# A change to a kernel

A Trainium2 kernel in Tile. Each change is traced through the code before it is run; then its result is given, and at the end why.

## The inputs

From the reference program:

~~~python
D_MODEL = 1024
BATCH = 1
SEQ = 512
DEPTH = 1
D_FF = 2816
A_WIDTH = 512
A_GROUPS = 8
A_GROUP_DIM = A_WIDTH // A_GROUPS
CHUNK = 128
B_HEADS = 8
B_QK_DIM = 64
B_V_DIM = 2 * B_QK_DIM
B_WIDTH = B_HEADS * B_V_DIM
ROPE_THETA = 500000.0
ROT_DIM = B_QK_DIM // 4
Q_BLOCK = 128
NORM_EPS = 1e-6
LN_EPS = 1e-5
COL_SIZES = (D_MODEL, D_MODEL, 2 * A_WIDTH,
             B_HEADS * 2 * B_QK_DIM, B_HEADS * 2 * B_QK_DIM, B_WIDTH)
IN_COLS = sum(COL_SIZES)
COL_SPLITS = tuple(int(c) for c in np.cumsum(COL_SIZES)[:-1])
_first_inputs = first_inputs
_narrow_inputs = first_inputs
D_SSM = 512
SSM_GROUP = 16
N_SSM_GROUPS = D_SSM // SSM_GROUP
SSM_STATE = 64
D_ATTN = D_MODEL - D_SSM
HEAD_DIM = 64
N_Q_HEADS = D_ATTN // HEAD_DIM
N_KV_HEADS = 2
Q_PER_KV = N_Q_HEADS // N_KV_HEADS
KV_DIM = N_KV_HEADS * HEAD_DIM
D_IN = D_SSM + D_ATTN + 2 * KV_DIM
WINDOW = 128
BLOCK = 128
N_BUCKETS = 32
MAX_DISTANCE = 128
CONV_WIDTH = 3
N_MOD = 6
EPS = 1e-6
NEG_INF = -1e30
def setup_inputs(seed=0):
    out = dict(first_inputs(seed))
    for name, value in second_inputs(seed + 1).items():
        if name != "x":
            out[name + "_2"] = value
    return out
def setup_inputs(seed=0):
    import zlib
    import numpy as np
    out = dict(_drawn_inputs(seed))
    spreads = {}
    factors = {'a_ln_gain': 4.415,
     'a_ln_bias': 4.485,
     'b_lambda_q1': 53.12,
     'norm1_w_2': 4.799,
     'lam_re_2': 64.0,
     'lam_im_2': 38.496,
     'log_dt_2': 45.56,
     'ssm_b_re_2': 48.976,
     'ssm_b_im_2': 52.64,
     'ssm_c_re_2': 53.52,
     'ssm_c_im_2': 51.296,
     'b_glu_2': 8.0,
     'q_norm_w_2': 8.0,
     'k_norm_w_2': 8.0,
     'sinks_2': 189.535,
     'out_norm_ssm_2': 6.604,
     'out_norm_attn_2': 6.439,
     'norm2_w_2': 4.353,
     'conv_b_2': 8.0}
    for name, (base, spread) in spreads.items():
        noise = np.random.default_rng([zlib.crc32(name.encode()), seed]).standard_normal(out[name].shape)
        drawn = base * np.exp(spread * noise) if base else spread * noise
        out[name] = jnp.asarray(drawn.astype(out[name].dtype))
    for name, factor in factors.items():
        out[name] = (out[name] * factor).astype(out[name].dtype)
    return out
~~~

## The kernel

This version passes the check below. Parts that the changes do not touch are left out, as marked.

~~~python
import math
from collections import deque
from contextlib import ExitStack
import numpy as np
import concourse.bass as bass
import concourse.tile as tile
from concourse import mybir
from concourse._compat import with_exitstack
from concourse.masks import make_identity
F32 = mybir.dt.float32
F32R = mybir.dt.float32r
I32 = mybir.dt.int32
AF = mybir.ActivationFunctionType
ALU = mybir.AluOpType
AX = mybir.AxisListType
PSUM = bass.MemoryType.PSUM
DRAM = bass.MemoryType.DRAM
P = 128
S = 512
D = 1024
DFF = 2816
NFF = DFF // P
EPS = 1e-6
LN_EPS = 1e-5
NEG = -1e30
PI_LO = 3.1415925
# ... lines 27 to 29 left out
MAGIC = 12582912.0
LAM_INIT = 0.8 - 0.6 * math.exp(-0.3 * 0)
NSLOT = 70
def t5_runs():
    n = np.arange(128)
    large = 16 + (np.log(np.maximum(n, 1) / 16) / math.log(128 / 16) * 16).astype(np.int32)
    bucket = np.where(n < 16, n, np.minimum(large, 31))
    runs, start = [], 0
    for i in range(1, 129):
        if i == 128 or bucket[i] != bucket[start]:
            runs.append((int(bucket[start]), start, i))
            start = i
    return runs
@with_exitstack
def hybrid_blocks_kernel(ctx: ExitStack, tc: tile.TileContext, A: dict, out: bass.AP, dbg=None):
    nc = tc.nc
    A = {k: (v[0] if v.shape[0] == 1 and len(v.shape) > 1 else v) for k, v in A.items()}
    out = out[0]
    ctx.enter_context(tc.manual_schedule())
    cp = ctx.enter_context(tc.tile_pool(name="consts", bufs=1))
    apool = ctx.enter_context(tc.tile_pool(name="acts", bufs=NSLOT))
    rp = ctx.enter_context(tc.tile_pool(name="raw", bufs=3))
    wp = ctx.enter_context(tc.tile_pool(name="split", bufs=3))
    sp = ctx.enter_context(tc.tile_pool(name="small", bufs=40))
    pp = ctx.enter_context(tc.tile_pool(name="psum", bufs=8, space=PSUM))
    dp = ctx.enter_context(tc.tile_pool(name="scratch", bufs=1, space=DRAM))
    V, SC, G, T = nc.vector, nc.scalar, nc.gpsimd, nc.tensor
    count = [0]
    def nm(s):
        count[0] += 1
        return f"{s}_{count[0]}"
    def slot(d=F32):
        n = nm("a")
        return apool.tile([P, 512], d, tag="a", name=n)
    def small(w=16):
        n = nm("s")
        return sp.tile([P, 16], F32, tag="s", name=n)[:, :w]
    def ps():
        n = nm("ps")
        return pp.tile([P, 512], F32, tag="mm", name=n)
    def const(shape, name, d=F32):
        return cp.tile(shape, d, tag=name, name=name)
    def dram(shape, name):
        return dp.tile(shape, F32, tag=name, name=name)
    def f32(t):
        return t.bitcast(F32)
    def dump(name, t):
        if dbg is not None and name in dbg:
            nc.sync.dma_start(dbg[name], t)
    class Stream:
        def __init__(s):
            s.raws, s.units = [], []
            s.left, s.tiles = [], {}
            s.nraw = s.nsplit = s.ntaken = s.live = 0
            s.ready = {}
            s.rest = deque()
        def raw(s, src, shape):
            s.raws.append((src, shape))
            s.left.append(0)
            return len(s.raws) - 1
        def unit(s, rid, view=None, fn=None, also=None):
            s.units.append((rid, view, fn, also))
            s.left[rid] += 1
        def pump(s, most=3):
            while s.nraw < len(s.raws) and s.live < most:
                src, (a, b) = s.raws[s.nraw]
                n = nm("raw")
                t = rp.tile([P, 2048], F32, tag="raw", name=n)
# ... lines 98 to 106 left out
        def split(s):
# ... lines 108 to 115 left out
            else:
# ... lines 117 to 119 left out
                hi = wp.tile([P, 1024], F32R, tag="hi", name=n + "h")
                lo = wp.tile([P, 1024], F32R, tag="lo", name=n + "l")
# ... lines 122 to 131 left out
                def rest():
                    for q, h, l in parts:
                        V.tensor_tensor(l, q, f32(h), ALU.subtract)
                    if also:
                        also(raw)
                    s.used(rid)
# ... lines 138 to 142 left out
        def used(s, rid):
            s.left[rid] -= 1
            if s.left[rid] == 0:
                s.live -= 1
                del s.tiles[rid]
            s.pump()
        def finish(s):
            while s.rest:
                s.rest.popleft()()
        def ahead(s, n=2):
            s.finish()
            while s.nsplit < len(s.units):
                have = sum(1 for i in range(s.ntaken, s.nsplit) if s.units[i][2] is None)
                if have >= n:
                    break
                s.split()
        def take(s, keep=2):
            while s.units[s.ntaken][2] is not None:
                if s.ntaken >= s.nsplit:
                    s.split()
                s.ntaken += 1
            if s.ntaken >= s.nsplit:
                s.split()
            s.finish()
            w = s.ready.pop(s.ntaken)
            s.ntaken += 1
            s.ahead(keep)
            return w
    ws = Stream()
    def kview(w, r0, nk, c0, nc_):
        return w[r0 : r0 + nk * P, c0 : c0 + nc_].rearrange("(k p) c -> p k c", p=P)
    def add_cols(w, c0, ncols, also=None):
        for c in range(c0, c0 + ncols, 256):
            r = ws.raw(kview(w, 0, 8, c, 256), (8, 256))
            for j in range(2):
                ws.unit(r, lambda t, j=j: t[:, :, j * P : (j + 1) * P],
                        also=also and not j and (lambda t, i=(c - c0) // 256: also(t, i)))
    def add_slab(w, c0, ncols=512, r0=0, nk=8, kpu=2, also=None):
        kpr = 2048 // ncols
        for k in range(0, nk, kpr):
            n = min(kpr, nk - k)
            r = ws.raw(kview(w, r0 + k * P, n, c0, ncols), (n, ncols))
            for j in range(0, n, kpu):
                ws.unit(r, lambda t, j=j: t[:, j : j + kpu, :], also=also and (lambda t, k=k, j=j: also(t[:, j : j + kpu], k + j)))
    def mixed_rows(w, c0, nc_):
        v = w[0:512, c0 : c0 + nc_].rearrange("(a j g h) c -> a g j h c", a=2, j=8, g=2)
        return [v[f // 2, f % 2] for f in range(4)]
    def add_half(w, r0, mixed=False, most=4):
        for c in range(0, 1024, 512):
            r = ws.raw(mixed_rows(w, c, 512) if mixed else kview(w, r0, 4, c, 512), (4, 512))
            for j in range(2):
                add = lambda r=r, j=j: ws.unit(r, lambda t: t[:, :, j * 256 : (j + 1) * 256])
                if most > c // 256 + j:
                    add()
        return add
    def add_glu(w):
        r = ws.raw(mixed_rows(w, 0, 512), (4, 512))
        for a in range(2):
            ws.unit(r, lambda t, a=a: [t[:, :, 256 * a : 256 * a + 256].rearrange("p k (j g h) -> p g k j h", j=8, g=2)[:, g] for g in range(2)])
# ... lines 202 to 220 left out
    def add_mod(it):
        cg, k = it
        r = ws.raw(A["w_mod_2"][k * P : (k + 1) * P, cg * 2048 : (cg + 1) * 2048].rearrange("p (a b) -> p a b", b=512), (4, 512))
        ws.unit(r, fn=lambda t, cg=cg, k=k: mod_step(t, cg, k))
    def add_down(w, fillers=()):
        fillers = deque(fillers)
        for r_ in range(2):
            for k in range(0, NFF, 4):
                n = min(4, NFF - k)
                r = ws.raw(kview(w, k * P, n, r_ * 512, 512), (n, 512))
                for j in range(0, n, 2):
                    ws.unit(r, lambda t, j=j: t[:, j : j + 2, :])
                if fillers:
                    add_mod(fillers.popleft())
        assert not fillers
# ... lines 236 to 259 left out
    def tick(n=1):
        ws.finish()
        for _ in range(n):
            while sides:
                try:
                    next(sides[0])
                    break
                except StopIteration:
                    sides.popleft()
    def drain():
        while sides:
            tick()
# ... lines 272 to 302 left out
        def columns():
            cols = const([P, n], name)
            p = ps()
            T.transpose(p[:, :n], rows[:n, :P], ident[:n, :n])
            V.tensor_copy(cols, p[:, :n])
            C.update({key: cols[:, at[key] : at[key] + r] for key, _, r, _ in specs})
        return columns
    def rows_of(name):
        a = A[name]
        if len(a.shape) == 1:
            return a.rearrange("(r p) -> r p", p=P)
        return a
    C = {}
    xin = {}
    def load_x(c, eng=nc.sync):
        for t in range(0, 4, 2):
            xin[c, t] = slot()
            eng.dma_start(xin[c, t].rearrange("p (t c) -> p t c", t=2),
                          A["x"][t * P : (t + 2) * P, c * 256 : c * 256 + 256].rearrange("(t p) c -> p t c", p=P))
# ... lines 322 to 329 left out
    def warm_up(n):
        for _ in range(n):
            T.transpose(idle[:, :P], ident, ident)
# ... lines 333 to 338 left out
    def mm(p, a, b, first, last):
        T.matmul(p, a, b, start=first, stop=last)
    def mmw(p, wh, wl, xh_, xl_, first, last):
        mm(p, wh, xh_, first, False)
        mm(p, wh, xl_, False, False)
        mm(p, wl, xh_, False, last)
    def mmx(p, xh_, xl_, wh, wl, first, last):
        mm(p, xh_, wh, first, False)
        mm(p, xh_, wl, False, False)
        mm(p, xl_, wh, False, last)
    waiting = deque()
    def later(fn):
        waiting.append(fn)
        while len(waiting) > 1:
            waiting.popleft()()
    def flush():
        while waiting:
            waiting.popleft()()
    def sumsq(m, src, scale=1.0, before=None, eng=None):
        q = slot()
        if m == 0:
            st["acc"] = q
        acc = st["acc"]
        SC.activation(q, src, AF.Square, scale=scale)
        def rest():
            if before is not None:
                before()
            if m:
                (eng or V).tensor_tensor(acc, acc, q, ALU.add)
        later(rest)
    def new_x(m, gain, src, to, scale=1.0, eng=None):
        h, l = slot(F32R), slot(F32R)
        SC.activation(h, src, AF.Copy, scale=gain)
        to[0][m], to[1][m] = h, l
        sumsq(m, src, scale, lambda: V.scalar_tensor_tensor(l, src, gain, f32(h), ALU.mult, ALU.subtract), eng)
    def split_act(src, eng=V):
        h, l = slot(F32R), slot(F32R)
        SC.activation(h, src, AF.Copy)
        eng.tensor_tensor(l, src, f32(h), ALU.subtract)
        return h, l
    def steps(*fns):
        def gen():
            for f in fns:
                f()
                yield
        sides.append(gen())
    def nop():
        pass
    def warm_sqrt():
        t = small(1)
        SC.activation(t, eps_t[:, 0:1], AF.Sqrt)
# ... lines 390 to 403 left out
    def norm_rows(rc):
        q, r = ps(), slot()
        for t in range(4):
            T.transpose(q[:, t * P : (t + 1) * P], rc[:, t : t + 1].broadcast_to([P, P]), ident)
        SC.copy(r, q)
        return r
    def rsqrt_small(dst, src, scale, which=0):
        SC.activation(dst, src, AF.Sqrt, bias=eps_t[:, which : which + 1], scale=scale)
        V.reciprocal(dst, dst)
    def interleaved(pa, pb, wa, wb, hook, after=False):
# ... lines 414 to 514 left out
        def __init__(s, hid):
            s.hid, s.parts = hid, {}
        def start(s):
            s.ahead(0, 0, 2)
        def ahead(s, rnd, k, n):
            for _ in range(n):
                if k >= NFF:
                    rnd, k = rnd + 1, 0
                if rnd < 2 and (rnd, k) not in s.parts:
                    s.parts[rnd, k] = split_act(s.hid[k])
                k += 1
# ... lines 526 to 553 left out
        def begin():
            if ticks > 1:
                yield
            st["rc"] = norm_begin()
            yield
        def gate_up(i, pg, pu):
            if i == 0:
                held.append((pg, pu))
                sides.appendleft(begin())
                return
            if i == 1:
                st["r"] = norm_rows(st["rc"])
            held.append((pg, pu))
            while held:
                gate_up_1(*held.pop(0))
        def gate_up_1(pg, pu):
            r = st["r"]
            g, u = slot(), slot()
            V.tensor_tensor(g, pg, r, ALU.mult)
            SC.activation(g, g, AF.Silu)
            V.tensor_tensor(u, pu, r, ALU.mult)
            V.tensor_tensor(u, u, g, ALU.mult)
            hid.append(u)
        down = Down(hid)
        pair_layer(NFF, gate_up, ticks, down.start, mid=mid)
        def done(rnd, t, p):
            m = 4 * rnd + t
            if m == 4:
                warm_sqrt()
            n = slot()
            V.scalar_tensor_tensor(n, p, 0.5, x[m], ALU.mult, ALU.add)
            x[m] = n
            if True:
                new_x(m, C[next_gain][:, m : m + 1], n, (xh, xl))
            if m == 7:
                flush()
        down_layer(down, False, done)
    def reduce_angle(a, tmp):
        V.tensor_scalar(tmp, a, 1.0 / (2 * math.pi), MAGIC, ALU.mult, ALU.add)
        V.tensor_scalar(tmp, tmp, MAGIC, None, ALU.subtract)
        for c in (TWO_PI_1, TWO_PI_2, TWO_PI_3):
            V.scalar_tensor_tensor(a, tmp, -c, a, ALU.mult, ALU.add)
        V.tensor_scalar(a, a, PI_LO, -PI_LO, ALU.min, ALU.max)
    def sin_cos(sin, cos, a):
        SC.activation(sin, a, AF.Sin)
        SC.activation(cos, a, AF.Abs)
        SC.activation(cos, cos, AF.Sin, scale=-1.0, bias=halfpi)
    E = {}
# ... lines 602 to 749 left out
    def cmul(dr, di, ar, ai, br, bi, t, e=V):
        e.tensor_tensor(dr, ar, br, ALU.mult)
        e.tensor_tensor(t, ai, bi, ALU.mult)
        e.tensor_tensor(dr, dr, t, ALU.subtract)
        e.tensor_tensor(di, ar, bi, ALU.mult)
        e.tensor_tensor(t, ai, br, ALU.mult)
        e.tensor_tensor(di, di, t, ALU.add)
# ... lines 757 to 890 left out
                    def bc(a):
                        return a[:, jx].unsqueeze(2).broadcast_to([P, 16, 8])
                    def vc(a):
                        return a[:, jx].unsqueeze(1).broadcast_to([P, 16, 8])
# ... lines 895 to 904 left out
                def cc_(a):
                    return a[:, jx].unsqueeze(1).broadcast_to([P, 9, 16])
                def pc_(a):
                    return a[:, jx].unsqueeze(2).broadcast_to([P, 9, 16])
# ... lines 909 to 960 left out
    def mod_cols(cg, acc, c0):
        p, t = ps(), small(4)
        for i in range(4):
            T.transpose(p[:, i * P : (i + 1) * P], acc[c0 // 4][:, i * P : (i + 1) * P], ident)
        c = 16 * cg + c0
        V.tensor_reduce(t, p.rearrange("p (i k) -> p i k", k=P), AX.X, ALU.add)
        V.tensor_tensor(modT[:, c : c + 4], t, C["bm"][:, c : c + 4], ALU.add)
        if c == 36:
            E["scale2"] = mod_scale("scale2", 32, "norm2_w_2")
    def mod_scale(name, c, key):
        m = const([P, 8], name)
        V.tensor_scalar(m, modT[:, c : c + 8], 1.0, None, ALU.add)
        V.tensor_tensor(m, m, C[key], ALU.mult)
        return m
# ... lines 975 to 1011 left out
    def mod_rows(i):
        q = ps()
        mm(q, ones, E["g2raw"][i], True, True)
        E["g2"][i] = E["g2b"][i]
        V.tensor_tensor(E["g2"][i], q, E["g2b"][i], ALU.add)
    xp = {}
    def x_in(m):
        p = xp[m] = ps()
        for t in range(4):
            T.transpose(p[:, t * P : (t + 1) * P], xin[m // 2, t // 2 * 2][:, (t % 2) * 256 + (m % 2) * P : (t % 2) * 256 + (m % 2 + 1) * P], ident)
        gain = C["ffn1_norm"][:, m : m + 1]
        xh[m], xl[m] = slot(F32R), slot(F32R)
        SC.activation(xh[m], p, AF.Copy, scale=gain)
        V.scalar_tensor_tensor(xl[m], p, gain, f32(xh[m]), ALU.mult, ALU.subtract)
    def x_square(m):
        sumsq(m, xp[m], eng=G)
        x[m] = slot()
        V.tensor_copy(x[m], xp.pop(m))
        flush()
# ... lines 1031 to 1034 left out
        if 2 <= k < 6:
            x_in(k + 2)
        if k >= 2:
            x_square(k - 2)
        if k == 6:
            ws.ahead(1)
            ws.finish()
        if k == 7:
            x_square(6)
            x_square(7)
            next(sides[0])
    x_in(0)
    x_in(1)
    warm_up(10)
    ws.split()
    ws.finish()
    ws.split()
    sides.append(prep_cols())
    others = [g() for g in (prep_bias, prep_gmlp, prep_rope, prep_s5)]
    sides.extend(others)
    ffn("mix_norm", 2, beside_x)
    drain()
    uT = []
    held = []
    def done_u(i, p):
        held.append(p)
        if i == 0:
            return
        if i == 1:
            st["rc"] = norm_begin()
            return
        if i == 2:
            st["r"] = norm_rows(st["rc"])
        while held:
            u = slot()
            V.tensor_tensor(u, held.pop(0), st["r"], ALU.mult)
            SC.activation(u, u, AF.Gelu)
            uT.append(u)
    cols_layer(4, done_u, xh, xl)
    r, rc = st["r"], st["rc"]
    vt = []
    mv = const([P, 4, 2], "lnmv")
    def done_v(t, p):
        v = slot()
        SC.activation(v, p, AF.Gelu, scale=rc[:, t : t + 1])
        s = small(6)
        V.bn_stats(s, v)
        V.bn_aggr(mv[:, t], s)
        vt.append(v)
    slab_layer(done_v)
    yah, yal = [None] * 4, [None] * 4
    def gmlp_gen():
        rs = const([P, 4], "lnrs")
        rsqrt_small(rs, mv[:, :, 1], 1.0, 1)
        lng, lnb = E["ln"]
        for i, v in enumerate(vt):
            V.tensor_scalar(v, v, mv[:, i, 0:1], rs[:, i : i + 1], ALU.subtract, ALU.mult)
            V.tensor_tensor(v, v, lng, ALU.mult)
            V.tensor_tensor(v, v, lnb, ALU.add)
            yield
        yield
        for f in range(4):
            p = ps()
            for c in range(4):
                for g2 in range(2):
                    g = 2 * f + g2
                    mm(p[g2 * 64 : g2 * 64 + 64, c * P : (c + 1) * P], vt[c][:, g * 64 : g * 64 + 64],
                       E["wst"][g // 4][:, (g % 4) * P : (g % 4 + 1) * P], True, True)
            y = slot()
            V.tensor_tensor(y.rearrange("p (c t) -> p c t", t=P), p.rearrange("p (c t) -> p c t", t=P),
                            E["bs"][:, f].unsqueeze(1).broadcast_to([P, 4, P]), ALU.add)
            V.tensor_tensor(y, y, uT[f], ALU.mult)
            yah[f], yal[f] = split_act(y)
            yield
    sides.append(gmlp_gen())
    qT, kT, vh = [None] * 8, [None] * 8, [None] * 8
    def qk_slab(which, half):
        zs = []
        ssq = const([P, 4, 8], nm("qkss"))
        tcs, tss = E["rope" + which]
        def done(t, p):
            z, q = slot(), slot()
            SC.activation(z, p, AF.Copy, scale=rc[:, t : t + 1])
            SC.activation(q, z, AF.Square)
            later(lambda: V.tensor_reduce(ssq[:, t], q.rearrange("p (h d) -> p h d", d=64), AX.X, ALU.add))
            zs.append(z)
        def rope(t):
            z3 = zs[t].rearrange("p (h d) -> p h d", d=64)
            V.tensor_tensor(z3, z3, ssq[:, t].unsqueeze(2).broadcast_to([P, 8, 64]), ALU.mult)
            sc = slot()
            s3 = sc[:, 0:256].rearrange("p (a h d) -> p a h d", a=2, d=16)
            tcb = tcs[:, t].unsqueeze(1).broadcast_to([P, 8, 16])
            V.tensor_tensor(s3[:, 0], z3[:, :, 0:16], tcb, ALU.mult)
            V.tensor_tensor(s3[:, 1, :, 0:8], z3[:, :, 8:16], tss[:, t, 0:8].unsqueeze(1).broadcast_to([P, 8, 8]), ALU.mult)
            V.tensor_tensor(s3[:, 1, :, 8:16], z3[:, :, 0:8], tss[:, t, 8:16].unsqueeze(1).broadcast_to([P, 8, 8]), ALU.mult)
            V.tensor_tensor(z3[:, :, 0:16], s3[:, 0], s3[:, 1], ALU.add)
        def trans():
            dst = qT if which == "q" else kT
            col = E["gv"][:, 0:1] if which == "q" else E["gv"][:, 1:2]
            f = ssq.rearrange("p t h -> p (t h)")
            rsqrt_small(f, f, 1.0 / 64)
            yield
            for t in range(4):
                rope(t)
                if t % 2:
                    yield
            yield
            pt = [ps() for _ in range(4)]
            for t in range(4):
                for h in range(4):
                    T.transpose(pt[h][:, t * P : (t + 1) * P], zs[t][:, h * P : (h + 1) * P], ident)
                if t == 1:
                    yield
            for h in range(4):
                o = slot()
                SC.activation(o, pt[h], AF.Copy, scale=col)
                dst[4 * half + h] = o
                yield
        slab_layer(done, 2)
        flush()
        sides.append(trans())
    parts = {}
    def split_qk(h, i):
        parts.setdefault(h, []).append(split_act((qT, kT)[i][h], G))
    qk_slab("q", 0)
    qk_slab("q", 1)
    qk_slab("k", 0)
    qk_slab("k", 1)
    steps(lambda: split_qk(0, 0), lambda: split_qk(0, 1))
    for half in range(2):
        for h in range(4):
            vh[4 * half + h] = slot()
        def done(t, p, half=half):
            for h in range(4):
                o = vh[4 * half + h][:, t * P : (t + 1) * P]
                i = p[:, h * P : (h + 1) * P]
                if h % 2:
                    SC.activation(o, i, AF.Copy, scale=rc[:, t : t + 1])
                else:
                    V.tensor_scalar(o, i, rc[:, t : t + 1], None, ALU.mult)
        slab_layer(done, 2)
    drain()
    ybh, ybl = [None] * 8, [None] * 8
    def attn_gen():
        items = [(h, qb) for h in range(8) for qb in range(4)]
        o_t, o_ss = {}, {}
        soft, trs = {}, {}
        def scores(h, qb):
            n = (qb + 1) * P
            pr_ = [ps(), ps()]
            for m in range(2):
                rows = slice(m * 64, m * 64 + 64)
                mmx(pr_[m][:, :n], *(t[rows, qb * P : n] for t in parts[h][0]), *(t[rows, :n] for t in parts[h][1]), True, True)
            if qb == 3:
                del parts[h]
            e, s = [], small(10)
            for m in range(2):
                d = pr_[m][:, n - P : n]
                V.tensor_tensor(d, d, cmask, ALU.add)
                V.tensor_reduce(s[:, m : m + 1], pr_[m][:, :n], AX.X, ALU.max, negate=True)
                t = slot()
                SC.activation(t[:, :n], pr_[m][:, :n], AF.Exp, bias=s[:, m : m + 1], accum_out=s[:, 2 + m : 3 + m])
                e.append(t)
            V.reciprocal(s[:, 4:6], s[:, 2:4])
            V.scalar_tensor_tensor(s[:, 6:7], s[:, 5:6], E["neglam"], s[:, 2:3], ALU.mult, ALU.mult)
            V.scalar_tensor_tensor(e[0][:, :n], e[1][:, :n], s[:, 6:7], e[0][:, :n], ALU.mult, ALU.add)
            soft[h, qb] = (e[0], s)
        def transposes(h, qb):
            e, s = soft.pop((h, qb))
            n = (qb + 1) * P
            p = ps()
            for k in range(qb + 1):
                T.transpose(p[:, k * P : (k + 1) * P], e[:, k * P : (k + 1) * P], ident)
            a = slot()
            SC.copy(a[:, :n], p[:, :n])
            trs[h, qb] = (a, s)
        def values(h, qb):
            a, s = trs.pop((h, qb))
            if qb == 0:
                o_t[h] = slot()
                o_ss[h] = const([P, 4], nm("oss"))
            p = ps()
            for k in range(qb + 1):
                mm(p[:, :P], a[:, k * P : (k + 1) * P], vh[h][:, k * P : (k + 1) * P], k == 0, k == qb)
            o = o_t[h][:, qb * P : (qb + 1) * P]
            V.tensor_scalar(o, p[:, :P], s[:, 4:5], None, ALU.mult)
            SC.activation(a[:, :P], o, AF.Square, accum_out=o_ss[h][:, qb : qb + 1])
        def finish(h):
            V.reciprocal(o_ss[h], o_ss[h])
            o3 = o_t[h].rearrange("p (q d) -> p q d", d=P)
            V.tensor_tensor(o3, o3, o_ss[h].unsqueeze(2).broadcast_to([P, 4, P]), ALU.mult)
        def out_t(h):
            p = ps()
            for qb in range(4):
                T.transpose(p[:, qb * P : (qb + 1) * P], o_t[h][:, qb * P : (qb + 1) * P], ident)
            a, b = slot(F32R), slot(F32R)
            SC.activation(a, p, AF.Copy, scale=E["subln"])
            V.scalar_tensor_tensor(b, p, E["subln"], f32(a), ALU.mult, ALU.subtract)
            ybh[h], ybl[h] = a, b
        n = len(items)
        roots = {19: (0, 1, 2, 3), 31: (4, 5, 6), n + 3: (7,)}
        fin, outs = deque(), deque()
        for i in range(n + 4):
            if 0 <= i - 2 < n:
                transposes(*items[i - 2])
            if 0 <= i - 4:
                h, qb = items[i - 4]
                values(h, qb)
            if i < n:
                scores(*items[i])
            if i % 4 in (0, 2) and i < n - 4:
                split_qk(i // 4 + 1, (0, 2).index(i % 4))
            if i in roots:
                for j, h in enumerate(roots[i]):
                    SC.activation(o_ss[h], o_ss[h], AF.Sqrt, bias=eps_t[:, 0:1], scale=1.0 / P)
                    fin.append((i + 1 + j, h))
            if outs and outs[0][0] <= i:
                out_t(outs.popleft()[1])
            if fin and fin[0][0] <= i:
                finish(fin[0][1])
                outs.append((i + 2, fin.popleft()[1]))
            yield
        for _, h in fin:
            finish(h)
            outs.append((0, h))
        for _ in range(4):
            yield
            if len(outs) > 1:
                out_t(outs.popleft()[1])
        while outs:
            out_t(outs.popleft()[1])
            yield
    sides.append(attn_gen())
    ga, gb = [], []
    def gate(lst):
        def done(i, p):
            g = slot()
            V.tensor_tensor(g, p, r, ALU.mult)
            SC.activation(g, g, AF.Tanh, scale=0.5)
            lst.append(g)
        return done
    cols_layer(8, gate(ga), xh, xl, 2)
    def done_a(i, p):
        V.scalar_tensor_tensor(ga[i], ga[i], 1.0, p, ALU.add, ALU.mult)
    half_layer(4, yah, yal, done_a, 2)
    cols_layer(8, gate(gb), xh, xl, 2)
    mh, ml = [None] * 8, [None] * 8
    def done_b(i, p):
        V.scalar_tensor_tensor(gb[i], gb[i], 1.0, p, ALU.add, ALU.mult)
        V.tensor_tensor(gb[i], gb[i], ga[i], ALU.add)
        h, l = slot(F32R), slot(F32R)
        SC.activation(h, gb[i], AF.Copy)
        later(lambda: V.tensor_tensor(l, gb[i], f32(h), ALU.subtract))
        mh[i], ml[i] = h, l
        if i == 7:
            flush()
    cols_layer(8, done_b, ybh, ybl, mid=lambda k: tick() if k < 7 else drain())
    def done_o(i, p):
        if i == 4:
            warm_sqrt()
        n = slot()
        V.scalar_tensor_tensor(n, p, 0.5, x[i], ALU.mult, ALU.add)
        x[i] = n
        new_x(i, C["ffn2_norm"][:, i : i + 1], n, (xh, xl))
        if i == 7:
            flush()
    cols_layer(8, done_o, mh, ml)
    ffn("scale1", 1)
    drain()
    def modulated(m, r, scale, shift):
        if m == 0:
            st["h"] = ([], [])
        h = slot()
        V.tensor_tensor(h, x[m], r, ALU.mult)
        a, b, l = slot(F32R), slot(), slot(F32R)
        SC.activation(a, h, AF.Identity, scale=scale[:, m : m + 1], bias=shift[:, m : m + 1])
        if m % 2:
            V.tensor_scalar(b, h, scale[:, m : m + 1], shift[:, m : m + 1], ALU.mult, ALU.add)
        else:
            SC.activation(b, h, AF.Identity, scale=scale[:, m : m + 1], bias=shift[:, m : m + 1])
        later(lambda: V.tensor_tensor(l, b, f32(a), ALU.subtract))
        st["h"][0].append(a)
        st["h"][1].append(l)
    def use_modulated():
        flush()
        xh[:], xl[:] = st["h"]
    u_d = dram([32, 16, 8, 64], "u_d")
    s5 = {}
    def load_s5(key, src, n):
        three = len(src.shape) == 3
        s5[key] = []
        for i in range(n):
            t = slot()
            if three:
                nc.sync.dma_start(t.rearrange("p (a b) -> p a b", b=P), src[:, 4 * i : 4 * i + 4, :])
            else:
                nc.sync.dma_start(t, src[:, 512 * i : 512 * i + 512])
            s5[key].append(t)
    def slab256(done, by_k=False, mid=None):
        pt = [ps() for _ in range(4)]
        for u in range(2):
            w = ws.take()
            order = [(kk, t) for t in range(4) for kk in range(4)]
            if by_k and u == 0:
                order = [(kk, t) for kk in range(4) for t in range(4)]
            for i, (kk, t) in enumerate(order):
                k = 4 * u + kk
                mmx(pt[t][:, 0:256], xh[k][:, t * P : (t + 1) * P], xl[k][:, t * P : (t + 1) * P],
                    w[0][:, kk], w[1][:, kk], k == 0, k == 7)
                if u == 1 and kk == 3:
                    done(t, pt[t])
                if i % 4 == 3:
                    if mid is not None:
                        mid(u, i // 4)
                    tick()
    def heads_view(t, n):
        return t.rearrange("p (h d) -> p h d", d=64)[:, :n]
    v2 = slot()
    kss = const([P, 4, 2], "kss")
    kz = slot()
    kd = [slot(), slot()]
    k2 = [None, None]
    held_kv = []
    def done_kv(t, p):
        if t == 0:
            held_kv.append(p)
        else:
            done_kv_1(t, p)
    def done_kv_1(t, p):
        n, z, v = slot(), kz[:, t * P : (t + 1) * P], v2[:, t * P : (t + 1) * P]
        V.scalar_tensor_tensor(z, p[:, 0:P], st["rc"][:, t : t + 1], st["kv"][:, 0:P], ALU.mult, ALU.add)
        V.scalar_tensor_tensor(v, p[:, P:256], st["rc"][:, t : t + 1], st["kv"][:, P:256], ALU.mult, ALU.add)
        q = slot()
        SC.activation(q[:, 0:P], z, AF.Square)
        later(lambda: V.tensor_reduce(kss[:, t], heads_view(q, 2), AX.X, ALU.add))
    def shift_row(key, to):
        q = ps()
        mm(q[:, 0:256], ones, part[key][:, 0:256], True, True)
        SC.copy(to, q[:, 0:256])
    def mid_kv(u, i):
        if (u, i) == (0, 3):
            st["kv"] = slot()[:, 0:256]
            shift_row("kv", st["kv"])
        if (u, i) == (1, 0):
            st["rc"] = norm_begin()
            done_kv_1(0, *held_kv)
    slab256(done_kv, True, mid_kv)
    flush()
    load_s5("er", s5_e[0], 4)
    load_s5("ei", s5_e[1], 4)
    kf = kss.rearrange("p t h -> p (t h)")
    rsqrt_small(kf, kf, 1.0 / 64)
    for t in range(4):
        o = kd[t // 2][:, (t % 2) * 256 : (t % 2) * 256 + 256].rearrange("p (g r d) -> p g r d", g=2, r=2)
        for g in range(2):
            V.tensor_scalar(o[:, g], kz[:, t * P + g * 64 : t * P + g * 64 + 64].unsqueeze(1).broadcast_to([P, 2, 64]),
                            kss[:, t, g : g + 1], None, ALU.mult)
    qn = const([P, 1], "qn2")
    V.tensor_scalar(qn, C["q_norm_w_2"], 0.125, None, ALU.mult)
    def k_trans():
        for g in range(2):
            p = ps()
            for t in range(4):
                c = (t % 2) * 256 + g * P
                T.transpose(p[:, t * P : (t + 1) * P], kd[t // 2][:, c : c + P], ident)
            k2[g] = slot()
            SC.activation(k2[g], p, AF.Copy, scale=C["k_norm_w_2"])
    qs = slot()
    qss, qz, q2 = {}, {}, [None] * 4
    def q_half(half):
        qss[half] = const([P, 4, 4], f"qss{half}")
        qz[half] = [slot(), slot()]
        def done(t, p):
            z = qz[half][t // 2][:, (t % 2) * 256 : (t % 2) * 256 + 256]
            V.scalar_tensor_tensor(z, p[:, 0:256], st["rc"][:, t : t + 1], qs[:, 256 * half : 256 * half + 256], ALU.mult, ALU.add)
            q = slot()
            SC.activation(q[:, 0:256], z, AF.Square)
            later(lambda: V.tensor_reduce(qss[half][:, t], heads_view(q, 4), AX.X, ALU.add))
        def mid(u, i):
            if (u, i) == (0, 1) and half == 0:
                st["r"] = norm_rows(st["rc"])
            if (u, i) == (0, 3):
                shift_row(("q", half), qs[:, 256 * half : 256 * half + 256])
        slab256(done, False, mid)
        flush()
        f = qss[half].rearrange("p t h -> p (t h)")
        rsqrt_small(f, f, 1.0 / 64)
        for i in range(2):
            z3 = qz[half][i].rearrange("p (t h d) -> p (t h) d", t=2, d=64)
            V.tensor_tensor(z3, z3, f[:, 8 * i : 8 * i + 8].unsqueeze(2).broadcast_to([P, 8, 64]), ALU.mult)
    def q_trans(half):
        for j in range(2):
            p = ps()
            for t in range(4):
                c = (t % 2) * 256 + j * P
                T.transpose(p[:, t * P : (t + 1) * P], qz[half][t // 2][:, c : c + P], ident)
            o = slot()
            SC.activation(o, p, AF.Copy, scale=qn)
            q2[2 * half + j] = o
    Bt = []
    for i in range(4):
        b = slot()
        h0 = 4 * (i // 2) + i % 2
        for h in range(2):
            nc.sync.dma_start(b[:, 256 * h : 256 * h + 256],
                              bias_w.rearrange("h q i -> h (q i)")[h0 + 2 * h, 127 : 127 + P * 383].rearrange("(q i) -> q i", i=383)[:, 0:256])
        Bt.append(b)
# ... lines 1442 to 1447 left out
    def two(t, h0):
        return t[:, h0 : h0 + 3 : 2]
# ... lines 1450 to 1484 left out
    def pv2(n, i):
# ... lines 1486 to 1496 left out
        if i % 2 == 1:
# ... lines 1498 to 1501 left out
            if g == 1:
                SC.activation(a, y2[n], AF.Square, accum_out=yss[:, n : n + 1])
    items = [(n, 2 * half + i) for half in range(2) for n in range(4) for i in range(2)]
    def item(i):
        if i < len(items):
            sc2(*items[i])
        if 0 <= i - 2 < len(items):
            tr2(*items[i - 2])
        if i == len(items) + 1:
            warm_sqrt()
        if 0 <= i - 4 < len(items):
            pv2(*items[i - 4])
    m8t = [slot(), slot()]
    def m8_tables():
        for i in range(2):
            m3 = m8t[i].rearrange("p (j c) -> p j c", c=64)
            V.tensor_copy(m3, E["m8"][:, 8 * i : 8 * i + 8].unsqueeze(2).broadcast_to([P, 8, 64]))
            V.memset(m3[:, :, 0], 0.0)
    U, rot, sv, zs = [], {}, {}, {}
    def done_u2(i, p):
        u, a = slot(), slot()
        V.tensor_tensor(a, p, st["r"], ALU.mult)
        SC.activation(u.rearrange("p (s c) -> p c s", s=8), a.rearrange("p (c s) -> p c s", s=8), AF.Identity, bias=st["shifts"][:, i : i + 1])
        nc.scalar.dma_start(u_d.rearrange("g h s c -> (g h) (s c)")[i * P : (i + 1) * P], u)
        t = slot()
        nc.gpsimd.dma_start(t.rearrange("p (g c) -> p g c", c=64), u_d.rearrange("g h s c -> (h s) g c")[:, 8 * i : 8 * i + 8])
        U.append(t)
# ... lines 1529 to 1547 left out
    def s5_scan(half):
        a, b = rot[half]
        zr, zi = slot(), slot()
        V.tensor_tensor_scan(zr, m8t[half], a, 0.0, ALU.mult, ALU.add)
        V.tensor_tensor_scan(zi, m8t[half], b, 0.0, ALU.mult, ALU.add)
        rot[half] = (zr, zi)
# ... lines 1554 to 1557 left out
        def sh(v, lo):
            return v.rearrange("p (j c) -> p j c", c=64)[:, :, lo : lo + 63]
# ... lines 1560 to 1574 left out
                def th(t):
                    return t.rearrange("p (t h) -> p t h", t=8)
# ... lines 1577 to 1601 left out
    def z_split(half):
        for f in (2 * half, 2 * half + 1):
            zh[f], zl[f] = split_act(zT[f])
# ... lines 1605 to 1612 left out
    load_s5("sin", s5_tab[1], 2)
    acts = [lambda i=i: item(i) for i in range(len(items) + 4)]
    acts.insert(2, lambda: q_trans(1))
    def attn_norm(a, b):
        rsqrt_small(yss[:, a:b], yss[:, a:b], 1.0 / 512)
        for n in range(a, b):
            V.tensor_scalar(y2[n], y2[n], yss[:, n : n + 1], None, ALU.mult)
# ... lines 1620 to 1654 left out
    def done_o2(i, p):
        n = slot()
        V.scalar_tensor_tensor(n, p, modT[:, 16 + i : 17 + i], x[i], ALU.mult, ALU.add)
        x[i] = n
# ... lines 1659 to 1664 left out
    def done_g(i, p):
        t = slot()
        SC.activation(t, p, AF.Tanh, scale=0.5, bias=E["hb"][:, i : i + 1])
        V.scalar_tensor_tensor(t, t, 1.0, zT[i], ALU.add, ALU.mult)
        new_x(i, E["hg"][:, i : i + 1], t, (ym_h, ym_l), 0.5)
        if i == 3:
            flush()
# ... lines 1672 to 1689 left out
    def mid_o3(k):
        if k == 1:
            st["rc"] = norm_begin(512, True)
        if k == 3:
            st["rs"] = norm_rows(st["rc"])
    half_layer(4, ym_h[:4], ym_l[:4], done_o3, mid=mid_o3)
    xt = {}
    def x_tokens(cg, t):
        p = ps()
        for m in range(4):
            T.transpose(p[:, m * P : (m + 1) * P], x[4 * cg + m][:, t * P : (t + 1) * P], ident)
        xt[cg, t] = slot()
        SC.copy(xt[cg, t], p)
    hid = [None] * NFF
    def done_up(i, pval, pgate):
        col = {w: (C[w][:, i : i + 1], C[w][:, i + NFF : i + NFF + 1]) for w in ("w0", "w1", "w2", "cb")}
        v, g = slot(), slot()
        SC.activation(g, pgate, AF.Identity, scale=col["w2"][1], bias=col["cb"][1])
        SC.activation(v, pval, AF.Identity, scale=col["w2"][0], bias=col["cb"][0])
        V.scalar_tensor_tensor(g[:, 1:], pgate[:, :511], col["w1"][1], g[:, 1:], ALU.mult, ALU.add)
        V.scalar_tensor_tensor(g[:, 2:], pgate[:, :510], col["w0"][1], g[:, 2:], ALU.mult, ALU.add)
        SC.activation(g, g, AF.Silu)
        V.scalar_tensor_tensor(v[:, 1:], pval[:, :511], col["w1"][0], v[:, 1:], ALU.mult, ALU.add)
        V.scalar_tensor_tensor(v[:, 2:], pval[:, :510], col["w0"][0], v[:, 2:], ALU.mult, ALU.add)
        V.tensor_tensor(v, v, g, ALU.mult)
        hid[i] = v
    def woven_pair(hook):
        wa, wb = ws.take(1), ws.take(1)
        pa, pb = ps(), ps()
        interleaved(pa, pb, wa, wb, hook, True)
        return [pa, pb]
    def beside_first(k):
        if k == 4:
            st["rc"] = norm_begin(soon=True)
        if k == 5:
            ws.finish()
        if k == 6:
            st["r"] = norm_rows(st["rc"])
    def beside_second(k):
        if k == 1:
            ws.ahead(1)
        modulated(k, st["r"], E["scale2"], modT[:, 24:32])
        if k == 6:
            pc = ps()
            for i in range(4):
                mm(pc[:, i : i + 1], part["up", i % 2][:, i // 2 * P : i // 2 * P + P], ones[:, 0:1], True, True)
            st["shifts"] = const([P, 4], "shifts2")
            V.tensor_copy(st["shifts"], pc[:, 0:4])
    pairs = [woven_pair(beside_first), woven_pair(beside_second)]
    use_modulated()
    def scaled(i):
        for j, p in enumerate(pairs[i]):
            t = slot()
            V.tensor_tensor(t, p, st["r"], ALU.mult)
            SC.activation(t, t, AF.Identity, bias=st["shifts"][:, 2 * i + j : 2 * i + j + 1])
            pairs[i][j] = t
# ... lines 1746 to 1750 left out
    def done_d(rnd, t, p):
        o = slot()
        V.tensor_tensor(o, p, E["g2"][rnd], ALU.mult)
        V.tensor_tensor(o, o, xt[rnd, t], ALU.add)
        nc.sync.dma_start(out[t * P : (t + 1) * P, rnd * 512 : rnd * 512 + 512], o)
    down_layer(down, True, done_d)
_INS = ['x', 'positions', 'ffn1_norm', 'ffn1_w_gate', 'ffn1_w_up', 'ffn1_w_down', 'mix_norm', 'w_in', 'a_ln_gain',
# ... lines 1758 to 1763 left out
_OUTS = [((1, 512, 1024), 'float32')]
def kernel(**inputs):
# ... lines 1766 to 1772 left out
    for name in _INS:
        a = _np.ascontiguousarray(inputs[name])
        arrays[f"in_{name}_dram"] = a
        args[name] = nc.dram_tensor(f"in_{name}_dram", a.shape, _mybir.dt.from_np(a.dtype), kind="ExternalInput").ap()
    outs = []
    for i, (shape, dtype) in enumerate(_OUTS):
        dt = _mybir.dt.from_np(_np.dtype(dtype))
        outs.append(nc.dram_tensor(f"out_{i}_dram", shape, dt, kind="ExternalOutput").ap())
# ... lines 1781 to 1786 left out
~~~

## The check

Each version is built for the chip and then run in the instruction-level simulator with its race detector on. The run must end, and the outputs must be finite and agree with the reference within bounds. A version can fail by a data race, a semaphore race, a deadlock, NaN or inf, wrong values, a read of memory that it has not written, or a refusal by the build. The simulator fills memory that was never written with NaN and refuses most reads of bytes that still belong to an earlier tile. Tile gives a tile its slot at its first write; tiles of one tag take their slots in the order in which the code first writes them, while other ready work may be reordered; a deadlock over slots is found when the kernel is built.

## Change 1, to the kernel above

~~~diff
--- before.py
+++ after.py
@@ -1232,13 +1232,13 @@
             V.scalar_tensor_tensor(b, p, E["subln"], f32(a), ALU.mult, ALU.subtract)
             ybh[h], ybl[h] = a, b
         n = len(items)
-        roots = {19: (0, 1, 2, 3), 31: (4, 5, 6), n + 3: (7,)}
+        roots = {20: (0, 1, 2, 3), 31: (4, 5, 6), n + 5 - 1: (7,)}
         fin, outs = deque(), deque()
-        for i in range(n + 4):
-            if 0 <= i - 2 < n:
-                transposes(*items[i - 2])
-            if 0 <= i - 4:
-                h, qb = items[i - 4]
+        for i in range(n + 5):
+            if 0 <= i - 3 < n:
+                transposes(*items[i - 3])
+            if 0 <= i - 5:
+                h, qb = items[i - 5]
                 values(h, qb)
             if i < n:
                 scores(*items[i])
~~~

### Trace

1. The diff, in order.
 - `roots`: key 19 becomes 20 for heads 0 to 3; key 31 for heads 4 to 6 stays; `n + 3` becomes `n + 5 - 1`, so 35 becomes 36 with n = 32.
 - `range(n + 4)` becomes `range(n + 5)`: i runs 0 to 36.
 - `transposes` lag 2 becomes 3: touches `soft`, tag "a" slots, one "mm" bank.
 - `values` lag 4 becomes 5: touches `trs`, `o_t`, `o_ss`, one "mm" bank.

2. Indices at the ends. The first transpose is at i = 3 on item 0, whose `soft[0, 0]` was set by `scores` at i = 0. The first `values` is at i = 5, after `transposes` of item 0 filled `trs` at i = 3. The last transpose is at i = 34 (item 31), the last `values` at i = 36 (item 31). At i = 35 and 36 the guard `0 <= i - 3 < n` is false. Every pop finds its key, and no `items` index leaves 0 to 31.

3. Does the longer lag overrun the small pool? `s` is written in `scores` at i and last read as `s[:, 4:5]` in `values` at i + 5. About six are held at once out of 40 in tag "s", so the printed code gives no shortage.

4. Does the "a" tag run out? The transposed `a` still lives two iterations. `e[0]` lives from i to i + 3 instead of i + 2: one more slot. At i = 5, attention holds `a` of items 1 and 2, `e[0]` of items 3 and 4, the two new `e` tiles and one `o_t`, seven in all. Beside them the printed code holds 8 `x`, 16 `xh`/`xl`, 1 `r`, 8 `vh`, 8 `yah`/`yal`, 12 remaining `qT`/`kT` and 4 to 6 parts: about 65, plus the `ga` tiles made by then. The tick rate inside `cols_layer` is left out, as are slots held by `E`, so the total cannot be formed exactly. Nothing printed forces it past 70; this stays a possibility only.

5. Banks: an iteration still calls `ps()` once in `transposes`, once in `values` and twice in `scores`. Each bank is read within the call that filled it, so no PSUM tile crosses iterations and the deeper lag adds none.

6. Now the root times. Head h finishes its sums of squares at item 4h + 3, which now reaches `values` at i = 4h + 8. Head 3: 12 + 8 = 20. Root key 20 follows `values` in the body, so all four columns of `o_ss[0]` to `o_ss[3]` are written first. Head 7: 28 + 8 = 36, and key 36 is in the range. Both agree with the shift.

7. Key 31 was not moved. Head 4 ends at i = 24 and head 5 at i = 28, both earlier than 31. Head 6 ends at 24 + 8 = 32. Before the change it ended at 27 + 4 = 31, so 31 was exact. Is `o_ss[6]` complete at i = 31 now? At i = 31 the line `h, qb = items[i - 5]` gives item 26, which is (6, 2). Columns 0, 1 and 2 are written through `accum_out=o_ss[h][:, qb : qb + 1]`; column 3 belongs to item 27 at i = 32.

8. At i = 31, `SC.activation(o_ss[h], o_ss[h], AF.Sqrt, bias=eps_t[:, 0:1], scale=1.0 / P)` with h = 6 reads all four columns. Could another line have filled column 3? `o_ss[h] = const([P, 4], nm("oss"))` has a unique name and tag in the `consts` pool with bufs = 1, and no memset or copy follows; the only writer ahead of the Sqrt is the accumulator in `values`. The tile itself exists, made at i = 29 by item 24. Tile derives dependencies from accesses already traced, so it cannot make the Sqrt follow a write issued later in the program. The column is therefore read before anything wrote it.

9. What comes after: at i = 32 `values(6, 3)` overwrites column 3 with a raw sum of squares. `fin` got (34, 6), so `finish(6)` at i = 34 takes the reciprocal of that raw sum without the root. Even with the uninitialised read ignored, block 3 of head 6 would be scaled wrongly. This is met later than the read.

10. The tail: (37, 7) is left in `fin` at loop end, and `for _, h in fin: finish(h)` handles it. Heads 4 to 6 are finished at i = 32, 33 and 34, and `out_t` calls run at 34, 35 and 36. No further fault there.

11. Weighing: the slot growth of step 4 is only possible. The Sqrt over `o_ss[6]` at i = 31 reads a column never written, on every schedule. NaN from it and the wrong scale of step 9 are consequences of the same misplaced root. The forecast is a failure by a read of unwritten memory.

Verdict before the run: it reads memory that it has not written, or goes out of bounds (chance of passing: 3 in 100).

### Result

The version read memory that it had not written, or went out of bounds.

~~~text
RuntimeError: Attempt to read data for sbuf tensor oss_1051_6470 (id: 927) accessed memory that's partially uninitialized
~~~

## Trying a fix

Step 8 found this fault: `oss_1051_6470` carries the stem `nm("oss")` of `o_ss[h]`, and "partially uninitialized" fits column 3 of `o_ss[6]` at key 31. Only head 6 needs a later root; a separate key 32 leaves the schedule of heads 4 and 5 alone.

~~~diff
--- before.py
+++ after.py
@@ -1233,5 +1233,5 @@
             ybh[h], ybl[h] = a, b
         n = len(items)
-        roots = {20: (0, 1, 2, 3), 31: (4, 5, 6), n + 5 - 1: (7,)}
+        roots = {20: (0, 1, 2, 3), 31: (4, 5), 32: (6,), n + 5 - 1: (7,)}
         fin, outs = deque(), deque()
         for i in range(n + 5):
~~~

At i = 32 `values(6, 3)` precedes the root, so all four columns are written. `fin` then holds (33, 5) and (33, 6); one pop per iteration finishes heads 4, 5 and 6 at 32, 33 and 34, and `out_t` stays at 34, 35 and 36. No tile is added and only one Sqrt moves. The remaining risk is a fault that the simulator stopped short of, such as a late reader in left-out lines; it weighs little. Chance of passing: 91 in 100.

The patched version passed the check.

The pass confirms that the moved Sqrt of head 6 closes the read and that the lag of 5 builds; the patched version was not run on a chip. The patch cures the fault. It keeps the whole change: the Sqrt of head 6 moves from i = 31 to i = 32, and its `finish` stays at i = 34. A root for each head, straight after its fourth `values` call, would be another place to mend.

## Why change 1 failed

The root must follow the fourth `accum_out` write. The rule comes from the code: the Sqrt takes the whole `o_ss` tile, and each `values` call fills one column. Before the change key 31 was exact, and `values` stands above the roots in the same body, so equality was enough.

A chip would be harmed too (not run). The later write at i = 32 leaves a raw sum of squares in column 3, and `finish(6)` at i = 34 takes its reciprocal with no root, so the last query block of head 6 is scaled wrongly.

The trace in hindsight. The forecast was right, and by the real cause: steps 7 and 8 decide it.

Step 4 has one false count: "12 remaining `qT`/`kT`". At i = 5 `split_qk` has run for both tiles of heads 0 and 1 and, at i = 4, for `qT` of head 2, so 11 remain, with 6 part tiles. The sum is still about 65 before `ga`.

Step 4 rested on left-out lines (the tick rate in `cols_layer`, slots held by `E`). The patched version keeps the lag of 5, so its pass settles that the added slot fits.

Step 9's missing root is gone from the patched version.

To carry over. When a change lengthens a software pipeline's lag, check, group by group, that every hard-coded trigger iteration is no earlier than last item plus new lag; a trigger that was exact before must move with the lag, and one with enough slack may stay.
